# Two-layer conditioned transformer trunk with attention, windowed pooling and routed experts

A Trainium2 kernel in Tile, and a series of changes to it. Each change is traced through the code, then its result is given.

The kernel runs two layers over 256 tokens; each layer applies a mixer of attention and windowed pooling, a router, and sixteen experts taken in eight pairs. `Stream` loads weights over the SP queue into a ring of `NS` slots of 8 KiB in list order: `pump` issues tiles while fewer than `limit` are live, and `free` returns a tile and pumps again. Working tiles drawn by `slot()` share that ring, so `st.allow` lowers and raises the limit to leave room for them. The tensor engine does most products and the transposes into eight PSUM tiles of tag `ps`, and the vector, scalar and GpSimd engines do norms, softmax, rope, pooling and routing. Tile derives the semaphores and holds back each first write until a slot of its tag is free.

## The inputs

The reference program's inputs, by name, type and shape:

~~~text
x: float32 [1, 256, 1024]
c: float32 [1, 1024]
w_mod: float32 [2, 1024, 6144]
b_mod: float32 [2, 6144]
w_in: float32 [2, 1024, 2048]
w_pool: float32 [2, 4, 128, 128]
pool_scale: float32 [2, 512]
w_out: float32 [2, 1024, 1024]
ln1_g: float32 [2, 1024]
ln1_b: float32 [2, 1024]
w_router: float32 [1024, 16]
router_bias: float32 [16]
w_gate: float32 [2, 16, 1024, 512]
w_up: float32 [2, 16, 1024, 512]
w_down: float32 [2, 16, 512, 1024]
ln2_g: float32 [2, 1024]
ln2_b: float32 [2, 1024]
~~~

## The kernel

This version passes the check below.

~~~python
import math
from contextlib import ExitStack
import concourse.bass as bass
import concourse.tile as tile
from concourse import mybir
from concourse._compat import with_exitstack
F = mybir.dt.float32
BF = mybir.dt.bfloat16
FR = mybir.dt.float32r
I32 = mybir.dt.int32
AF = mybir.ActivationFunctionType
OP = mybir.AluOpType
AX = mybir.AxisListType
D = 1024
S = 256
DEPTH = 2
NH = 8
DH = 64
NE = 16
DE = 512
CAP = 64
NPAIR = NE // 2
WINDOWS = (2, 4, 8, 16)
ALPHA = (2 * DEPTH) ** 0.25
EPS = 1e-5
NEG = -1e30
NS = 20
SCRATCH = 2048
OFF = 1000.0
class Stream:
    def __init__(self, nc, pool, limit):
        self.nc, self.pool, self.limit = nc, pool, limit
        self.items, self.tiles = [], {}
        self.issued = 0
        self.live = 0
    def add(self, key, src):
        self.items.append((key, src))
    def pump(self):
        while self.issued < len(self.items) and self.live < self.limit:
            key, src = self.items[self.issued]
            self.issued += 1
            if callable(src):
                src()
                continue
            t = self.pool.tile([128, 2048], F, name="wr")
            v = t.rearrange("p (a b) -> p a b", a=src.shape[1])
            self.nc.sync.dma_start(v, src)
            self.tiles[key] = v
            self.live += 1
    def allow(self, limit):
        self.limit = limit
        self.pump()
    def get(self, key):
        return self.tiles[key]
    def free(self, key):
        del self.tiles[key]
        self.live -= 1
        self.pump()
@with_exitstack
def tile_trunk(ctx, tc, x, c, w_mod, b_mod, w_in, w_pool, pool_scale, w_out, ln1_g, ln1_b,
               w_router, router_bias, w_gate, w_up, w_down, ln2_g, ln2_b, rope_t, out):
    nc = tc.nc
    V, A, P, T = nc.vector, nc.scalar, nc.gpsimd, nc.tensor
    const = ctx.enter_context(tc.tile_pool(name="const", bufs=1))
    ring = ctx.enter_context(tc.tile_pool(name="ring", bufs=NS))
    big = ctx.enter_context(tc.tile_pool(name="big", bufs=1))
    s2p = ctx.enter_context(tc.tile_pool(name="s2p", bufs=7))
    prt = ctx.enter_context(tc.tile_pool(name="prt", bufs=1))
    s1p = ctx.enter_context(tc.tile_pool(name="s1p", bufs=3))
    tiny = ctx.enter_context(tc.tile_pool(name="tiny", bufs=2))
    psp = ctx.enter_context(tc.tile_pool(name="psp", bufs=8, space=bass.MemoryType.PSUM))
    ctx.enter_context(tc.manual_schedule())
    def ps():
        return psp.tile([128, 512], F, name="ps")
    def slot(dt=F):
        return ring.tile([128, 2048], dt, name="wr")
    def s2(n=512):
        return s2p.tile([128, 512], F, name="s2")[:, :n]
    st = Stream(nc, ring, 4)
    def add_mod(l, v):
        for q in range(4):
            st.add(("m", l, v, q), w_mod[l].rearrange("(p k) n -> p k n", k=8)
                   [:, 2 * q:2 * q + 2, v * D:(v + 1) * D])
    def add_in(l):
        w = w_in[l].rearrange("(k p) n -> p k n", p=128)
        for q in range(4):
            st.add(("in", l, "qk", q), w[:, 2 * q:2 * q + 2, 0:D])
        for i, nm in ((3, "p"), (2, "v")):
            for q in range(2):
                st.add(("in", l, nm, q), w[:, 4 * q:4 * q + 4, i * 512:(i + 1) * 512])
    def add_out(l):
        for q in (2, 3, 0, 1):
            st.add(("out", l, q), w_out[l].rearrange("(k p) n -> p k n", p=128)[:, 2 * q:2 * q + 2, :])
    def add_pair(l, i):
        for nm, w in (("g", w_gate), ("u", w_up), ("d", w_down)):
            for q in range(2):
                for e in (2 * i, 2 * i + 1):
                    src = w[l, e].rearrange("(p k) n -> p k n", p=128)
                    k = src.shape[1] // 2
                    st.add((nm, l, e, q), src[:, q * k:(q + 1) * k, :])
    xt = big.tile([128, 2, D], F, name="xt")
    wps = {}
    def load_wp(l):
        wps[l] = const.tile([128, 4, 128], F, name="wp", bufs=1)
        nc.sync.dma_start(wps[l], w_pool[l].rearrange("g c e -> c g e"))
    add_mod(0, 1)
    st.add("x", lambda: nc.sync.dma_start(xt, x[0].rearrange("(t p) d -> p t d", p=128)))
    add_mod(0, 0)
    for l in range(DEPTH):
        add_in(l)
        st.add(("wp", l), lambda l=l: load_wp(l))
        for v in (2, 4, 3):
            add_mod(l, v)
        add_out(l)
        add_mod(l, 5)
        if l + 1 < DEPTH:
            add_mod(l + 1, 1)
            add_mod(l + 1, 0)
        for i in range(NPAIR):
            add_pair(l, i)
    cc = const.tile([128, 8], F, name="cc")
    nc.sync.dma_start(cc, c.rearrange("a (p k) -> (a p) k", k=8))
    st.pump()
    condT = const.tile([128, 8, 32], F, name="condT")
    P.memset(condT, 0.0)
    th = tiny.tile([128, 8], F, name="th")
    A.activation(th, cc, AF.Tanh, scale=0.5)
    V.tensor_scalar(th, th, 0.5, 0.5, op0=OP.mult, op1=OP.add)
    V.tensor_mul(condT[:, :, 0], th, cc)
    NV = DEPTH * 6
    first = slot()
    brow, zt = first[:, 0:D], first[:, D:D + 512]
    A.dma_start(brow[0:NV], b_mod.rearrange("l (v d) -> (l v) d", d=D))
    norms = (ln1_g, ln1_b, ln2_g, ln2_b)
    P.memset(zt[0:32], 0.0)
    for j, a in enumerate(norms):
        A.dma_start(zt[4 * j:4 * j + 4], a.rearrange("l (n d) -> (l n) d", n=2))
    for j, v in enumerate((2, 5)):
        A.dma_start(zt[16 + 4 * j:20 + 4 * j], b_mod[:, v * D:(v + 1) * D].rearrange("l (n d) -> l n d", n=2))
    psrow = const.tile([8, 128], F, name="psrow")
    A.dma_start(psrow, pool_scale.rearrange("l (g p) -> (l g) p", p=128))
    cs = const.tile([128, 2, 16], F, name="cs")
    A.dma_start(cs, rope_t)
    wr = const.tile([128, 8, 32], F, name="wr_")
    P.memset(wr, 0.0)
    A.dma_start(wr[:, :, 0:NE], w_router.rearrange("(p k) e -> p k e", k=8))
    rb = const.tile([128, NE], F, name="rb")
    A.dma_start(rb, bass.AP(tensor=router_bias.tensor, offset=router_bias.offset, ap=[[0, 128], [1, NE]]))
    st.allow(NS - 1)
    jp = const.tile([128, 128], I32, name="jp")
    P.iota(jp, pattern=[[1, 128]], base=0, channel_multiplier=-1)
    ident = const.tile([128, 128], F, name="ident")
    V.tensor_scalar(ident, jp, 0.0, None, op0=OP.is_equal)
    mhalf = const.tile([128, 1], F, name="mhalf")
    V.memset(mhalf, -0.5)
    mask = const.tile([128, 128], F, name="mask")
    V.tensor_scalar(mask, jp, 0.0, NEG, op0=OP.is_gt, op1=OP.mult)
    tri = const.tile([128, 128], BF, name="tri")
    V.tensor_scalar(tri, jp, 0.0, None, op0=OP.is_gt)
    ones = const.tile([128, 128], BF, name="ones")
    V.memset(ones, 1.0)
    onesf = const.tile([128, 1], F, name="onesf")
    V.memset(onesf, 1.0)
    slots = const.tile([128, 128], F, name="slots")
    P.iota(slots, pattern=[[1, 128]], base=-int(OFF), channel_multiplier=0, allow_small_or_imprecise_dtypes=True)
    selm = const.tile([128, 2], F, name="selm")
    V.tensor_add(selm, ident[:, 0:64:32], ident[:, 64:128:32])
    sel16 = const.tile([128, 32], F, name="sel16")
    V.reduce_sum(sel16, ident.rearrange("p (j e) -> p e j", e=32), axis=AX.X)
    before = const.tile([128, 4, 4], F, name="before")
    V.memset(before, 0.0)
    for i in range(1, 4):
        V.memset(before[:, i, 0:i], 1.0)
    firstw = const.tile([128, 4], F, name="firstw")
    for g in range(4):
        V.memset(firstw[:, g:g + 1], 4.0 - g)
    rcnt = const.tile([128, 4, 16], F, name="rcnt")
    P.iota(rcnt, pattern=[[0, 4], [1, 16]], base=1, channel_multiplier=0, allow_small_or_imprecise_dtypes=True)
    for g, w in enumerate(WINDOWS):
        V.tensor_scalar(rcnt[:, g], rcnt[:, g], float(w), None, op0=OP.min)
    V.reciprocal(rcnt, rcnt)
    pscol = const.tile([128, 8], F, name="pscol")
    bcol = const.tile([128, 2, 8, 16], F, name="bcol")
    rowz = const.tile([128, 512], BF, name="rowz")
    selz = const.tile([128, 32], BF, name="selz")
    def bias_cols():
        t_ = ps()
        T.transpose(t_[:, 0:8], psrow, ident[0:8, 0:8])
        A.copy(pscol, t_[:, 0:8])
        b = ps()
        bv = b[:, 0:256].rearrange("p (m k r) -> p m k r", m=2, k=8)
        for k in range(8):
            T.transpose(bv[:, 0, k, 0:NV], brow[0:NV, k * 128:(k + 1) * 128], ident[0:NV, 0:NV])
            T.transpose(bv[:, 1, k, 0:NV], brow[0:NV, k::8], ident[0:NV, 0:NV])
        A.copy(bcol[:, :, :, 0:NV], bv[:, :, :, 0:NV])
    def row_parts():
        z = ps()
        id3 = s2(96)
        V.tensor_copy(id3[0:32].rearrange("p (g r) -> p g r", g=3), ident[0:32, None, 0:32].to_broadcast([32, 3, 32]))
        T.matmul(z[0:96], id3[0:32], zt[0:32], start=True, stop=True)
        zr, zb = s2(), s2p.tile([128, 512], BF, name="s2")
        P.memset(rowz, 0.0)
        V.tensor_copy(zb[0:96], z[0:96])
        V.tensor_copy(rowz[0:32], zb[0:32])
        V.tensor_sub(zr[0:96], z[0:96], zb[0:96])
        V.tensor_copy(zb[0:96], zr[0:96])
        V.tensor_copy(rowz[32:64], zb[32:64])
        V.tensor_sub(zr[0:96], zr[0:96], zb[0:96])
        V.tensor_copy(rowz[64:96], zr[64:96])
        V.tensor_add(selz, ident[:, 0:32], ident[:, 32:64])
        V.tensor_add(selz, selz, ident[:, 64:96])
    colt = {}
    gb = {}
    macc = {}
    def mod_mm(l, v):
        acc = ps()
        for q in range(4):
            w = st.get(("m", l, v, q))
            for kk in range(2):
                for n in range(2):
                    j = 2 * kk + n
                    T.matmul(acc[32 * j:32 * j + 32, :], condT[:, 2 * q + kk, :], w[:, kk, n * 512:(n + 1) * 512],
                             start=(q == 0), stop=(q == 3))
            st.free(("m", l, v, q))
        macc[l, v] = acc
    def mod_fin(l, v):
        acc = macc.pop((l, v))
        part = prt.tile([128, 512], F, name="part")
        V.tensor_copy(part, acc)
        if v == 5:
            spread(l, v, [(selm[:, n:n + 1], part) for n in range(2)])
            return
        b = ps()
        for k in range(4):
            T.transpose(b[:, k * 128:(k + 1) * 128], part[:, k * 128:(k + 1) * 128], ident)
        col = const.tile([128, 8], F, name=f"col{v}", bufs=2)
        V.reduce_sum(col.rearrange("p (n k) -> p n k", n=2),
                     b.rearrange("p (k o n r) -> p n k o r", k=4, o=2, n=2)[:, :, :, :, 0], axis=AX.X)
        V.scalar_tensor_tensor(col, col, 1.0 if v == 1 else 0.0, bcol[:, 0, :, 6 * l + v], op0=OP.add, op1=OP.add)
        colt[l, v] = col
    def spread(l, v, parts):
        t = big.tile([128, D], F, name="gb")
        for n, (sel, src) in enumerate(parts):
            b = ps()
            r = 16 + 4 * (2, 5).index(v) + 2 * l + n
            T.matmul(b, sel.to_broadcast([128, 128]), src, start=True, stop=False)
            T.matmul(b, selz[:, r:r + 1].to_broadcast([128, 128]), rowz, start=False, stop=True)
            A.copy(t[:, n * 512:(n + 1) * 512], b)
        gb[l, v] = t
    def mod_dve(l, v, acc):
        for q in range(4):
            w = st.get(("m", l, v, q))
            for kk in range(2):
                k = 2 * q + kk
                if k == 0:
                    V.tensor_scalar(acc, w[:, kk], condT[:, k, 0:1], None, op0=OP.mult)
                else:
                    V.scalar_tensor_tensor(acc, w[:, kk], condT[:, k, 0:1], acc, op0=OP.mult, op1=OP.add)
            st.free(("m", l, v, q))
    def mod_dve_fin(l, v, acc):
        if v == 2:
            spread(l, v, [(onesf, acc[:, n * 512:(n + 1) * 512]) for n in range(2)])
            return
        col = const.tile([128, 8], F, name=f"col{v}", bufs=2)
        for h in range(2):
            b = ps()
            for k in range(4):
                T.transpose(b[:, k * 128:(k + 1) * 128], acc[:, 4 * h + k::8], ident)
            V.reduce_sum(col[:, 4 * h:4 * h + 4], b.rearrange("p (k r) -> p k r", k=4), axis=AX.X)
        V.scalar_tensor_tensor(col, col, 1.0 if v == 4 else 0.0, bcol[:, 1, :, 6 * l + v], op0=OP.add, op1=OP.add)
        colt[l, v] = col
    def stats(src):
        b = tiny.tile([128, 2, 6], F, name="bn")
        for h in range(2):
            V.bn_stats(b[:, h, :], src[:, h * 512:(h + 1) * 512])
        return stats_end(b)
    def stats_end(b):
        mv = tiny.tile([128, 2], F, name="mv")
        V.bn_aggr(mv, b)
        rs = tiny.tile([128, 1], F, name="rs")
        V.tensor_scalar_add(rs, mv[:, 1:2], EPS)
        P.tensor_tensor(rs, rs, mhalf, op=OP.pow)
        return mv, rs
    def plain(dst, src):
        mv, rs = stats(src)
        V.tensor_scalar(dst, src, mv[:, 0:1], rs, op0=OP.subtract, op1=OP.mult)
    def affine(dst, src, tmp, G, B, st_=None):
        mv, rs = st_ or stats(src)
        V.scalar_tensor_tensor(tmp, src, mv[:, 0:1], G, op0=OP.subtract, op1=OP.mult)
        V.scalar_tensor_tensor(dst, tmp, rs, B, op0=OP.mult, op1=OP.add)
    def norm_rows(l, j):
        w = slot()
        ts = [w[:, 0:D], w[:, D:2 * D]]
        for i, t in enumerate(ts):
            for n in range(2):
                r = 4 * (j + i) + 2 * l + n
                b = ps()
                T.matmul(b, selz[:, r:r + 1].to_broadcast([128, 128]), rowz, start=True, stop=True)
                A.copy(t[:, n * 512:(n + 1) * 512], b)
        return ts
    def enter(l, t, hT, xn):
        plain(xn[:, t], xt[:, t])
        for h in range(2):
            b = ps()
            for k in range(4):
                kk = 4 * h + k
                T.transpose(b[:, k * 128:(k + 1) * 128], xn[:, t, kk * 128:(kk + 1) * 128], ident)
            for k in range(4):
                kk = 4 * h + k
                o, i = hT[:, kk, t * 128:(t + 1) * 128], b[:, k * 128:(k + 1) * 128]
                if h and t:
                    V.tensor_scalar(o, i, colt[l, 1][:, kk:kk + 1], colt[l, 0][:, kk:kk + 1], op0=OP.mult, op1=OP.add)
                else:
                    A.activation(o, i, AF.Identity, scale=colt[l, 1][:, kk:kk + 1], bias=colt[l, 0][:, kk:kk + 1])
    def mixer(l, hT, xn, ready):
        pq = [[ps(), ps()] for _ in range(2)]
        for t in range(2):
            ready(t)
            for q in range(4):
                w = st.get(("in", l, "qk", q))
                for kk in range(2):
                    for n in range(2):
                        k = 2 * q + kk
                        T.matmul(pq[t][n], hT[:, k, t * 128:(t + 1) * 128], w[:, kk, n * 512:(n + 1) * 512],
                                 start=(k == 0), stop=(k == 7))
                if t:
                    st.free(("in", l, "qk", q))
        acc2 = slot()
        acc = {2: acc2[:, 0:D], 4: acc2[:, D:2 * D]}
        mod_dve(l, 2, acc[2])
        acc3 = slot()
        acc[3] = acc3[:, 0:D]
        if l:
            mod_dve(l, 4, acc[4])
            mod_dve(l, 3, acc[3])
        qk = big.tile([128, 2, D], F, name="xn")
        for t in range(2):
            A.activation(qk[:, t, 0:512], pq[t][0], AF.Copy, scale=DH ** -0.5)
            A.copy(qk[:, t, 512:1024], pq[t][1])
        rope(qk)
        if not l:
            mod_dve(l, 4, acc[4])
        pp = [ps(), ps()]
        for q in range(2):
            w = st.get(("in", l, "p", q))
            for kk in range(4):
                k = 4 * q + kk
                for g in range(4):
                    T.matmul(pp[g // 2][:, (g % 2) * 256:(g % 2) * 256 + 256], w[:, kk, g * 128:(g + 1) * 128], hT[:, k, :],
                             start=(k == 0 and g % 2 == 0), stop=(k == 7), skip_group_check=True)
            st.free(("in", l, "p", q))
        zw = slot()
        pz = zw[:, 0:1088].rearrange("p (g s) -> p g s", g=4)
        SB = zw[:, 1088:1904].rearrange("p (g s) -> p g s", g=3)
        SA = slot()[:, 0:1088].rearrange("p (g s) -> p g s", g=4)
        P.memset(pz[:, :, 0:16], 0.0)
        for t in range(2):
            A.copy(pz[:, 2 * t:2 * t + 2, 16:272], pp[t].rearrange("p (g s) -> p g s", g=2))
        pr = pool(pz, SA, SB)
        w = slot()
        qT = w[:, 0:D].rearrange("p (c s) -> p c s", c=4)
        kT = w[:, D:2 * D].rearrange("p (c s) -> p c s", c=4)
        T0 = w[:, 0:D].rearrange("p (h s) -> p h s", h=8)
        for t in range(2):
            for n, dst in ((0, qT), (1, kT)):
                b = ps()
                for cq in range(4):
                    T.transpose(b[:, cq * 128:(cq + 1) * 128], qk[:, t, n * 512 + cq * 128:n * 512 + (cq + 1) * 128], ident)
                (A.copy if n else V.tensor_copy)(dst[:, :, t * 128:(t + 1) * 128], b.rearrange("p (c s) -> p c s", c=4))
        b0 = [ps(), ps()]
        for cq in range(4):
            for o in range(2):
                T.matmul(b0[o][:, cq * 128:(cq + 1) * 128], qT[64 * o:64 * o + 64, cq, 0:128],
                         kT[64 * o:64 * o + 64, cq, 0:128], start=True, stop=True)
        b1 = [[ps(), ps()] for _ in range(2)]
        for cq in range(4):
            for o in range(2):
                T.matmul(b1[cq // 2][o][:, (cq % 2) * 256:(cq % 2) * 256 + 256], qT[64 * o:64 * o + 64, cq, 128:256],
                         kT[64 * o:64 * o + 64, cq, :], start=True, stop=True)
        pv = [ps(), ps()]
        for q in range(2):
            w = st.get(("in", l, "v", q))
            for kk in range(4):
                k = 4 * q + kk
                for t in range(2):
                    T.matmul(pv[t], hT[:, k, t * 128:(t + 1) * 128], w[:, kk, :], start=(k == 0), stop=(k == 7))
            st.free(("in", l, "v", q))
        def softmax(Pt, bk, n, nh):
            nm = tiny.tile([128, 2, 4], F, name="nm", bufs=3)
            sm = tiny.tile([128, 4, 2], F, name="sm", bufs=3)
            for o in range(2):
                v = bk[o].rearrange("p (c s) -> p c s", c=nh)
                V.tensor_add(v[:, :, n - 128:n], v[:, :, n - 128:n], mask[:, None, :].to_broadcast([128, nh, 128]))
                V.tensor_reduce(nm[:, o, 0:nh], v, axis=AX.X, op=OP.max, negate=True)
                for c_ in range(nh):
                    A.activation(Pt[:, c_, o], v[:, c_], AF.Exp, bias=nm[:, o, c_:c_ + 1], accum_out=sm[:, c_, o:o + 1])
            return sm
        def normal(eng, Pt, sm, n, nh):
            V.reciprocal(sm[:, 0:nh], sm[:, 0:nh])
            eng.tensor_mul(Pt, Pt, sm[:, 0:nh, :, None].to_broadcast([128, nh, 2, n]))
        w = slot()
        vt = w[:, 0:D].rearrange("p (t d) -> p t d", t=2)
        P0 = w[:, D:2 * D].rearrange("p (c o s) -> p c o s", c=4, o=2)
        sm0 = softmax(P0, b0, 128, 4)
        normal(V, P0, sm0, 128, 4)
        w = slot()
        P1 = [w[:, hf * D:(hf + 1) * D].rearrange("p (c o s) -> p c o s", c=2, o=2) for hf in range(2)]
        for hf in range(2):
            sm1 = softmax(P1[hf], b1[hf], 256, 2)
            normal(V, P1[hf], sm1, 256, 2)
        for t in range(2):
            A.copy(vt[:, t], pv[t])
        if not l:
            mod_dve(l, 3, acc[3])
        catT = big.tile([128, 8, S], F, name="hT")
        P0h = P0.rearrange("p c o s -> p (c o) s")
        for j in range(2):
            b = ps()
            for hh in range(4):
                T.transpose(b[:, hh * 128:(hh + 1) * 128], P0h[:, 4 * j + hh], ident)
            A.copy(T0[:, 4 * j:4 * j + 4], b.rearrange("p (h s) -> p h s", h=4))
        b = ps()
        for cq in range(4):
            for o in range(2):
                h = 2 * cq + o
                T.matmul(b[64 * o:64 * o + 64, cq * 128:(cq + 1) * 128], vt[:, 0, h * 64:(h + 1) * 64], T0[:, h],
                         start=True, stop=True, skip_group_check=True)
        A.copy(catT[:, 0:4, 0:128], b.rearrange("p (c s) -> p c s", c=4))
        pool_out(l, pr, catT)
        py = [[ps(), ps()] for _ in range(2)]
        def out_mm(t):
            for n in range(2):
                for q in (2, 3, 0, 1):
                    w = st.get(("out", l, q))
                    for kk in range(2):
                        k = 2 * q + kk
                        T.matmul(py[t][n], catT[:, k, t * 128:(t + 1) * 128], w[:, kk, n * 512:(n + 1) * 512],
                                 start=(q == 2 and kk == 0), stop=(q == 1 and kk == 1))
                    if t == 1 and n == 1:
                        st.free(("out", l, q))
        out_mm(0)
        mod_dve_fin(l, 2, acc[2])
        for hf in range(2):
            T1 = [s2().rearrange("p (h s) -> p h s", h=4) for _ in range(2)]
            Ph = P1[hf].rearrange("p c o s -> p (c o) s")
            for j in range(2):
                b = ps()
                for hh in range(4):
                    T.transpose(b[:, hh * 128:(hh + 1) * 128], Ph[:, hh, j * 128:(j + 1) * 128], ident)
                A.copy(T1[j], b.rearrange("p (h s) -> p h s", h=4))
            b = ps()
            for c2 in range(2):
                for j in range(2):
                    for o in range(2):
                        hh = 2 * c2 + o
                        h = 4 * hf + hh
                        T.matmul(b[64 * o:64 * o + 64, c2 * 128:(c2 + 1) * 128], vt[:, j, h * 64:(h + 1) * 64], T1[j][:, hh],
                                 start=(j == 0), stop=(j == 1), skip_group_check=True)
            A.copy(catT[:, 2 * hf:2 * hf + 2, 128:256], b[:, 0:256].rearrange("p (c s) -> p c s", c=2))
        mod_dve_fin(l, 4, acc[4])
        mod_dve_fin(l, 3, acc[3])
        st.allow(NS - 4)
        G, B = norm_rows(l, 0)
        sc2, sh2, g1 = colt[l, 4], colt[l, 3], gb[l, 2]
        wrp = const.tile([128, 8, 32], F, name="wrp", bufs=1)
        P.tensor_mul(wrp, wr, sc2[:, :, None].to_broadcast([128, 8, 32]))
        w = slot()
        xn2 = [w[:, t * D:(t + 1) * D] for t in range(2)]
        xnT = slot().rearrange("p (k s) -> p k s", k=8)
        def norms_of(t):
            z = xn2[t]
            bn = tiny.tile([128, 2, 6], F, name="bn")
            for n in range(2):
                c0 = slice(n * 512, (n + 1) * 512)
                V.tensor_mul(z[:, c0], py[t][n], g1[:, c0])
                V.scalar_tensor_tensor(z[:, c0], xt[:, t, c0], ALPHA, z[:, c0], op0=OP.mult, op1=OP.add)
                V.bn_stats(bn[:, n, :], z[:, c0])
            affine(xt[:, t], z, z, G, B, stats_end(bn))
            plain(z, xt[:, t])
        def turn(t):
            for h in range(2):
                b = ps()
                for k in range(4):
                    T.transpose(b[:, k * 128:(k + 1) * 128], xn2[t][:, 4 * h + k::8], ident)
                A.copy(xnT[:, 4 * h:4 * h + 4, t * 128:(t + 1) * 128], b.rearrange("p (k s) -> p k s", k=4))
        out_mm(1)
        norms_of(0)
        bb = ps()
        for k in range(8):
            j = k % 4
            T.matmul(bb[32 * j:32 * j + 32, 0:1], wr[:, k, :], sh2[:, k:k + 1], start=(k < 4), stop=(k >= 4))
        rbias = const.tile([128, 1], F, name="rbias", bufs=1)
        A.copy(rbias, bb[:, 0:1])
        turn(0)
        mod_mm(l, 5)
        norms_of(1)
        turn(1)
        bl = ps()
        for k in range(8):
            j = k % 4
            T.matmul(bl[32 * j:32 * j + 32, 0:S], wrp[:, k, :], xnT[:, k, :], start=(k < 4), stop=(k >= 4))
        rpart = s2(S)
        A.activation(rpart, bl[:, 0:S], AF.Identity, bias=rbias)
        xh = big.tile([128, 2, D], FR, name="hT")
        xl = big.tile([128, 2, D], FR, name="xn")
        def split():
            for t in range(2):
                A.copy(xh[:, t], xn2[t])
            for t in range(2):
                P.tensor_sub(xl[:, t], xn2[t], xh[:, t].bitcast(F))
        return xh, xl, rpart, split
    def rope(qk):
        for t in range(2):
            r = qk[:, t].rearrange("p (h d) -> p h d", d=DH)
            x1, x2 = r[:, :, 0:8], r[:, :, 8:16]
            co = cs[:, t:t + 1, 0:8].to_broadcast([128, 16, 8])
            si = cs[:, t:t + 1, 8:16].to_broadcast([128, 16, 8])
            tm = s2().rearrange("p (a h d) -> p a h d", a=4, d=8)
            V.tensor_mul(tm[:, 0], x1, co)
            V.tensor_mul(tm[:, 1], x2, si)
            V.tensor_mul(tm[:, 2], x2, co)
            V.tensor_mul(tm[:, 3], x1, si)
            V.tensor_sub(x1, tm[:, 0], tm[:, 1])
            V.tensor_add(x2, tm[:, 2], tm[:, 3])
    def pool(pz, SA, SB):
        P.tensor_add(SA[:, :, 1:272], pz[:, :, 1:272], pz[:, :, 0:271])
        P.tensor_add(SB[:, :, 3:272], SA[:, 1:4, 3:272], SA[:, 1:4, 1:270])
        P.tensor_add(SA[:, 2:4, 7:272], SB[:, 1:3, 7:272], SB[:, 1:3, 3:268])
        P.tensor_add(SB[:, 2, 16:272], SA[:, 3, 16:272], SA[:, 3, 8:264])
        res = []
        for g, w in enumerate(WINDOWS):
            s_ = SB[:, g - 1] if g % 2 else SA[:, g]
            P.tensor_mul(s_[:, 16:32], s_[:, 16:32], rcnt[:, g])
            P.tensor_scalar(s_[:, 32:272], s_[:, 32:272], 1.0 / w, 0.0, op0=OP.mult, op1=OP.add)
            P.tensor_sub(s_[:, 16:272], s_[:, 16:272], pz[:, g, 16:272])
            res.append(s_[:, 16:272])
        return res
    def pool_out(l, res, catT):
        wp = wps[l]
        for g2 in range(2):
            b = ps()
            for i in range(2):
                g = 2 * g2 + i
                T.matmul(b[:, i * 256:(i + 1) * 256], wp[:, g, :], res[g], start=True, stop=True)
            for i in range(2):
                g = 2 * g2 + i
                A.activation(catT[:, 4 + g, :], b[:, i * 256:(i + 1) * 256], AF.Identity,
                             scale=pscol[:, 4 * l + g:4 * l + g + 1])
    def router(l, rpart, split):
        pl = ps()
        lg = pl[:, 0:32].rearrange("p (t e) -> p t e", t=2)
        for t in range(2):
            T.matmul(lg[:, t], rpart[:, t * 128:(t + 1) * 128], sel16[:, 0:NE], start=True, stop=True)
        mod_fin(l, 5)
        if l + 1 < DEPTH:
            mod_mm(l + 1, 1)
        def tn(shape, name, dt=F):
            return tiny.tile([128] + shape, dt, name=name, bufs=1)
        mx = tn([2], "r_mx")
        sm = tn([2], "r_sm")
        V.tensor_reduce(mx, lg, axis=AX.X, op=OP.max, negate=True)
        ex = tn([2, 16], "r_ex")
        for t in range(2):
            A.activation(ex[:, t], lg[:, t], AF.Exp, bias=mx[:, t:t + 1], accum_out=sm[:, t:t + 1])
        split()
        V.reciprocal(sm, sm)
        se = tn([8, 4], "r_se")
        sv = se.rearrange("p (t g) e -> p t (g e)", t=2)
        V.tensor_mul(sv, ex, sm[:, :, None].to_broadcast([128, 2, 16]))
        V.tensor_add(sv, sv, rb[:, None, :].to_broadcast([128, 2, 16]))
        gt = tn([8, 4, 4], "r_gt")
        eq = tn([8, 4, 4], "r_eq")
        si = se[:, :, :, None].to_broadcast([128, 8, 4, 4])
        sj = se[:, :, None, :].to_broadcast([128, 8, 4, 4])
        V.tensor_tensor(gt, sj, si, op=OP.is_gt)
        V.tensor_tensor(eq, sj, si, op=OP.is_equal)
        V.tensor_mul(eq, eq, before[:, None, :, :].to_broadcast([128, 8, 4, 4]))
        V.tensor_add(gt, gt, eq)
        rk = tn([8, 4], "r_rk")
        V.reduce_sum(rk, gt, axis=AX.X)
        tp = tn([8, 4], "r_tp")
        V.scalar_tensor_tensor(tp, rk, 1.5, se, op0=OP.is_lt, op1=OP.mult)
        gs = tn([2, 4], "r_gs")
        V.reduce_sum(gs.rearrange("p t g -> p (t g)"), tp, axis=AX.X)
        gm = tn([2], "r_gm")
        V.reduce_max(gm, gs, axis=AX.X)
        fg = tn([2, 4], "r_fg")
        V.tensor_tensor(fg, gs, gm[:, :, None].to_broadcast([128, 2, 4]), op=OP.is_equal)
        V.tensor_mul(fg, fg, firstw[:, None, :].to_broadcast([128, 2, 4]))
        V.reduce_max(gm, fg, axis=AX.X)
        V.tensor_tensor(fg, fg, gm[:, :, None].to_broadcast([128, 2, 4]), op=OP.is_equal)
        M = tn([2, 16], "r_M", BF)
        V.scalar_tensor_tensor(M.rearrange("p t (g e) -> p (t g) e", g=4), rk, 1.5,
                               fg.rearrange("p t g -> p (t g)")[:, :, None].to_broadcast([128, 8, 4]),
                               op0=OP.is_lt, op1=OP.mult)
        pb = ps()
        pos = pb[:, 0:32].rearrange("p (t e) -> p t e", t=2)
        T.matmul(pos[:, 0], tri, M[:, 0], start=True, stop=True)
        T.matmul(pos[:, 1], ones, M[:, 0], start=True, stop=False)
        T.matmul(pos[:, 1], tri, M[:, 1], start=False, stop=True)
        pc = ps()
        T.matmul(pc[:, 0:16], ones, M[:, 0], start=True, stop=False)
        T.matmul(pc[:, 0:16], ones, M[:, 1], start=False, stop=True)
        posm = tn([2, 16], "r_posm")
        V.scalar_tensor_tensor(posm, M, -OFF, pos, op0=OP.mult, op1=OP.add)
        if l + 1 < DEPTH:
            mod_mm(l + 1, 0)
        def rest():
            gates = tn([2, 16], "r_gates")
            V.tensor_mul(gates, ex, M)
            V.reduce_sum(mx, gates, axis=AX.X)
            V.reciprocal(mx, mx)
            V.tensor_scalar(mx, mx, 0.5, None, op0=OP.mult)
            V.tensor_mul(gates, gates, mx[:, :, None].to_broadcast([128, 2, 16]))
            cnt = tiny.tile([128, 17], I32, name="r_cnt", bufs=1)
            V.tensor_copy(cnt[:, 0:16], pc[:, 0:16])
            V.reduce_max(cnt[:, 16:17], pc[:, 0:16], axis=AX.X)
            return gates, cnt
        return posm, rest
    def experts(l, xh, xl, posm, rest):
        sc2, sh2 = colt[l, 4], colt[l, 3]
        XE, GC, STt, GU, ACT, AT, O = {}, {}, {}, {}, {}, {}, {}
        SX = {}
        def onehot(i):
            e0 = 2 * i
            Sx = s2p.tile([128, 2, 4, 64], FR, name="s2")
            V.tensor_tensor(Sx, slots[:, None, None, 0:64].to_broadcast([128, 2, 4, 64]),
                            posm[:, :, e0:e0 + 4, None].to_broadcast([128, 2, 4, 64]), op=OP.is_equal)
            SX[i] = Sx
        def gather(i):
            Sx = SX[i]
            xe = slot().rearrange("p (k s) -> p k s", k=8)
            for h in range(4):
                b = ps()
                for k in range(2):
                    n = 0
                    for t in range(2):
                        for xs in (xh, xl):
                            T.matmul(b[:, k * 256:(k + 1) * 256], xs[:, t, 2 * h + k::8],
                                     Sx[:, t].rearrange("p e s -> p (e s)"), start=(n == 0), stop=(n == 3))
                            n += 1
                for k in range(2):
                    kk = 2 * h + k
                    o = xe[:, kk]
                    if h % 2:
                        V.tensor_scalar(o, b[:, k * 256:(k + 1) * 256], sc2[:, kk:kk + 1], sh2[:, kk:kk + 1],
                                        op0=OP.mult, op1=OP.add)
                    else:
                        A.activation(o, b[:, k * 256:(k + 1) * 256], AF.Identity, scale=sc2[:, kk:kk + 1],
                                     bias=sh2[:, kk:kk + 1])
            XE[i] = XE[i + 1] = xe
        def scatter(i):
            e0 = 2 * i
            Sg = s2().rearrange("p (t e s) -> p t e s", t=2, e=4)
            V.tensor_mul(Sg, SX[i].bitcast(F), gates[:, :, e0:e0 + 4, None].to_broadcast([128, 2, 4, 64]))
            for j in range(2):
                b = ps()
                for t in range(2):
                    T.transpose(b[:, t * 128:(t + 1) * 128], Sg[:, t, 2 * j:2 * j + 2].rearrange("p e s -> p (e s)"), ident)
                so = s1p.tile([128, S], FR, name="sT", bufs=3)
                V.tensor_scalar(so, b[:, 0:S], 0.0, None, op0=OP.is_gt)
                gc = tiny.tile([128, 1], F, name="gc", bufs=3)
                V.reduce_sum(gc, b[:, 0:S], axis=AX.X)
                STt[i + j], GC[i + j] = so, gc
        def gate_up(i):
            bs = {}
            for nm in ("g", "u"):
                bs[nm] = ps()
                for q in range(2):
                    for kk in range(4):
                        for j in range(2):
                            c0 = 128 * (i % 2) + 64 * j
                            T.matmul(bs[nm][64 * j:64 * j + 64, :], XE[i][:, 4 * q + kk, c0:c0 + 64],
                                     st.get((nm, l, 2 * i + j, q))[:, kk, :], start=(q == 0 and kk == 0),
                                     stop=(q == 1 and kk == 3))
                    for j in range(2):
                        st.free((nm, l, 2 * i + j, q))
            GU[i] = bs
        def silu(i):
            bs = GU.pop(i)
            th = s2()
            A.activation(th, bs["g"], AF.Tanh, scale=0.5)
            V.scalar_tensor_tensor(th, th, 1.0, bs["g"], op0=OP.add, op1=OP.mult)
            a = s2()
            V.tensor_mul(a, th, bs["u"])
            ACT[i] = a
        def act_t(i):
            b = ps()
            for k in range(4):
                T.transpose(b[:, k * 128:(k + 1) * 128], ACT[i][:, k::4], ident)
            a = s2().rearrange("p (k s) -> p k s", k=4)
            A.copy(a, b.rearrange("p (k s) -> p k s", k=4))
            AT[i] = a
        def down(i):
            bo = [ps(), ps()]
            for q in range(2):
                for kk in range(2):
                    k = 2 * q + kk
                    for n in range(2):
                        for j in range(2):
                            T.matmul(bo[n][64 * j:64 * j + 64, :], AT[i][:, k, 64 * j:64 * j + 64],
                                     st.get(("d", l, 2 * i + j, q))[:, kk, n * 512:(n + 1) * 512],
                                     start=(k == 0), stop=(k == 3))
                for j in range(2):
                    st.free(("d", l, 2 * i + j, q))
            w = slot(FR)
            oh, ol = w[:, 0:D], w[:, D:2 * D]
            for n in range(2):
                c0 = slice(n * 512, (n + 1) * 512)
                o = s2()
                V.scalar_tensor_tensor(o, bo[n], GC[i], g2[:, c0], op0=OP.mult, op1=OP.mult)
                A.copy(oh[:, c0], o)
                V.tensor_sub(ol[:, c0], o, oh[:, c0].bitcast(F))
            O[i] = (oh, ol)
        def combine(i):
            for t in range(2):
                for n in range(2):
                    c0 = slice(n * 512, (n + 1) * 512)
                    b = ps()
                    for j, o in enumerate(O[i]):
                        T.matmul(b, STt[i][:, t * 128:(t + 1) * 128], o[:, c0], start=(j == 0), stop=(j == 1))
                    V.tensor_add(xt[:, t, c0], xt[:, t, c0], b)
        g2 = gb[l, 5]
        st.allow(NS - 1)
        onehot(0)
        gather(0)
        gates, cnt = rest()
        for t in range(2):
            A.activation(xt[:, t], xt[:, t], AF.Copy, scale=ALPHA)
        for i in range(NPAIR):
            if i == NPAIR - 1:
                st.allow(NS - 5)
                nrm = norm_rows(l, 2)
            gate_up(i)
            if i == 0:
                st.allow(NS - 2)
                scatter(0)
                if l + 1 < DEPTH:
                    mod_fin(l + 1, 1)
                    mod_fin(l + 1, 0)
            silu(i)
            if i:
                combine(i - 1)
            if i % 2 and i + 1 < NPAIR:
                onehot(i + 1)
                gather(i + 1)
                act_t(i)
                scatter(i + 1)
            else:
                act_t(i)
            down(i)
        combine(NPAIR - 1)
        w_ = slot()
        w0, w1 = w_[:, 0:D], w_[:, D:2 * D]
        xo = slot()[:, 0:D]
        def over(e, base, n):
            pe = tiny.tile([128, 2], F, name="o_pe", bufs=1)
            V.tensor_scalar(pe, posm[:, :, e], -float(base), None, op0=OP.add)
            Sx = s2p.tile([128, 2, 128], FR, name="s2")
            V.tensor_tensor(Sx[:, :, 0:n], slots[:, None, 0:n].to_broadcast([128, 2, n]),
                            pe[:, :, None].to_broadcast([128, 2, n]), op=OP.is_equal)
            Sg = s2(256).rearrange("p (t s) -> p t s", t=2)
            V.tensor_mul(Sg[:, :, 0:n], Sx[:, :, 0:n].bitcast(F), gates[:, :, e, None].to_broadcast([128, 2, n]))
            xe = xo.rearrange("p (k s) -> p k s", k=8)
            for h in range(2):
                b = ps()
                for k in range(4):
                    m = 0
                    for t in range(2):
                        for xs in (xh, xl):
                            T.matmul(b[:, k * 128:k * 128 + n], xs[:, t, 4 * h + k::8], Sx[:, t, 0:n],
                                     start=(m == 0), stop=(m == 3))
                            m += 1
                for k in range(4):
                    kk = 4 * h + k
                    V.tensor_scalar(xe[:, kk, 0:n], b[:, k * 128:k * 128 + n], sc2[:, kk:kk + 1], sh2[:, kk:kk + 1],
                                    op0=OP.mult, op1=OP.add)
            b = ps()
            for t in range(2):
                T.transpose(b[0:n, t * 128:(t + 1) * 128], Sg[:, t, 0:n], ident)
            sg = s2(S)
            V.tensor_copy(sg[0:n], b[0:n, 0:S])
            bs = []
            for w in (w_gate, w_up):
                acc = ps()
                for q in range(4):
                    t_ = (w0, w1)[q % 2].rearrange("p (k n) -> p k n", k=2)
                    P.dma_start(t_, w[l, e].rearrange("(p k) n -> p k n", p=128)[:, 2 * q:2 * q + 2, :])
                    for kk in range(2):
                        k = 2 * q + kk
                        T.matmul(acc[0:n, :], xe[:, k, 0:n], t_[:, kk, :], start=(k == 0), stop=(k == 7))
                bs.append(acc)
            th = s2()
            A.activation(th[0:n], bs[0][0:n], AF.Tanh, scale=0.5)
            V.scalar_tensor_tensor(th[0:n], th[0:n], 1.0, bs[0][0:n], op0=OP.add, op1=OP.mult)
            a = s2()
            V.tensor_mul(a[0:n], th[0:n], bs[1][0:n])
            b = ps()
            for k in range(4):
                T.transpose(b[:, k * 128:k * 128 + n], a[0:n, k::4], ident[0:n, 0:n])
            aT = s2().rearrange("p (k s) -> p k s", k=4)
            V.tensor_copy(aT[:, :, 0:n], b.rearrange("p (k s) -> p k s", k=4)[:, :, 0:n])
            bo = [ps(), ps()]
            for k in range(4):
                t_ = (w0, w1)[k % 2]
                P.dma_start(t_, w_down[l, e].rearrange("(p k) n -> p k n", p=128)[:, k, :])
                for m in range(2):
                    T.matmul(bo[m][0:n, :], aT[:, k, 0:n], t_[:, m * 512:(m + 1) * 512], start=(k == 0), stop=(k == 3))
            o = xo
            for m in range(2):
                V.tensor_mul(o[0:n, m * 512:(m + 1) * 512], bo[m][0:n], g2[0:n, m * 512:(m + 1) * 512])
            for t in range(2):
                for m in range(2):
                    b = ps()
                    T.matmul(b, sg[0:n, t * 128:(t + 1) * 128], o[0:n, m * 512:(m + 1) * 512], start=True, stop=True)
                    V.tensor_add(xt[:, t, m * 512:(m + 1) * 512], xt[:, t, m * 512:(m + 1) * 512], b)
        most = nc.values_load(cnt[0:1, 16:17], min_val=0, max_val=S)
        with tc.If(most > CAP):
            for e in range(NE):
                ce = nc.values_load(cnt[0:1, e:e + 1], min_val=0, max_val=S)
                with tc.If(ce > CAP):
                    over(e, CAP, 128)
                    with tc.If(ce > CAP + 128):
                        over(e, CAP + 128, S - CAP - 128)
        return nrm
    mod_mm(0, 1)
    bias_cols()
    for l in range(DEPTH):
        hT = big.tile([128, 8, S], F, name="hT")
        xn = big.tile([128, 2, D], F, name="xn")
        if l == 0:
            mod_mm(0, 0)
            mod_fin(0, 1)
            mod_fin(0, 0)
            def ready(t):
                enter(0, t, hT, xn)
                if t:
                    row_parts()
        else:
            def ready(t):
                affine(xt[:, t], xt[:, t], xn[:, t], *nrm)
                enter(l, t, hT, xn)
        st.allow(NS - 7)
        xh, xl, rpart, split = mixer(l, hT, xn, ready)
        r = router(l, rpart, split)
        nrm = experts(l, xh, xl, *r)
    w = slot()
    for t in range(2):
        affine(xt[:, t], xt[:, t], w[:, t * D:(t + 1) * D], *nrm)
        nc.sync.dma_start(out[0, t * 128:(t + 1) * 128, :], xt[:, t])
_INS = ["x", "c", "w_mod", "b_mod", "w_in", "w_pool", "pool_scale", "w_out", "ln1_g", "ln1_b", "w_router",
        "router_bias", "w_gate", "w_up", "w_down", "ln2_g", "ln2_b"]
def _rope_table():
    import numpy as np
    inv = np.float32(500000.0) ** (-(np.arange(8, dtype=np.float32) * np.float32(2.0) / np.float32(16)))
    ang = np.arange(S, dtype=np.float32)[:, None] * inv[None, :].astype(np.float32)
    t = np.concatenate([np.cos(ang), np.sin(ang)], axis=1).astype(np.float32)
    return np.ascontiguousarray(t.reshape(2, 128, 16).transpose(1, 0, 2))
def kernel(**inputs):
    import numpy as _np
    import concourse.bacc as _bacc
    import concourse.tile as _tile
    from concourse import mybir as _mybir
    from concourse.bass_utils import run_bass_kernel_spmd as _run
    nc = _bacc.Bacc("TRN2", target_bir_lowering=False, num_devices=1, dynamic_dma_scratch_size=SCRATCH)
    arrays, args = {}, []
    inputs = dict(inputs)
    inputs["rope"] = _rope_table()
    for name in _INS + ["rope"]:
        a = _np.ascontiguousarray(inputs[name])
        arrays[f"in_{name}_dram"] = a
        args.append(nc.dram_tensor(f"in_{name}_dram", a.shape, _mybir.dt.from_np(a.dtype), kind="ExternalInput").ap())
    args.append(nc.dram_tensor("out_0_dram", (1, S, D), _mybir.dt.float32, kind="ExternalOutput").ap())
    with _tile.TileContext(nc) as tc:
        tile_trunk(tc, *args)
    r = _run(nc, [arrays], core_ids=[0])
    return r.results[0]["out_0_dram"]
~~~

## The check

Each version is built for the chip and then run in the instruction-level simulator with its race detector on. The run must end, and the outputs must be finite and agree with the reference within bounds. A version can fail by a data race (a PSUM bank conflict among them), a semaphore race, a deadlock, NaN or inf, wrong values, a read of memory that it has not written, or a refusal by the build. The simulator fills memory that was never written with NaN and refuses most reads of bytes that still belong to an earlier tile. Tile gives a tile its slot at its first write; tiles of one tag take their slots in the order in which the code first writes them, while other ready work may be reordered; a deadlock over slots is found when the kernel is built.

## Change 1, to the kernel above

~~~diff
--- before.py
+++ after.py
@@ -24,8 +24,7 @@
 ALPHA = (2 * DEPTH) ** 0.25
 EPS = 1e-5
 NEG = -1e30
-NS = 20
-SCRATCH = 2048
+NS = 18
 OFF = 1000.0
 class Stream:
     def __init__(self, nc, pool, limit):
@@ -76,7 +75,7 @@
         return ring.tile([128, 2048], dt, name="wr")
     def s2(n=512):
         return s2p.tile([128, 512], F, name="s2")[:, :n]
-    st = Stream(nc, ring, 4)
+    st = Stream(nc, ring, NS - 1)
     def add_mod(l, v):
         for q in range(4):
             st.add(("m", l, v, q), w_mod[l].rearrange("(p k) n -> p k n", k=8)
@@ -128,10 +127,10 @@
     V.tensor_scalar(th, th, 0.5, 0.5, op0=OP.mult, op1=OP.add)
     V.tensor_mul(condT[:, :, 0], th, cc)
     NV = DEPTH * 6
-    first = slot()
-    brow, zt = first[:, 0:D], first[:, D:D + 512]
+    brow = slot()[:, 0:D]
     A.dma_start(brow[0:NV], b_mod.rearrange("l (v d) -> (l v) d", d=D))
     norms = (ln1_g, ln1_b, ln2_g, ln2_b)
+    zt = prt.tile([128, 512], F, name="part")
     P.memset(zt[0:32], 0.0)
     for j, a in enumerate(norms):
         A.dma_start(zt[4 * j:4 * j + 4], a.rearrange("l (n d) -> (l n) d", n=2))
@@ -146,7 +145,6 @@
     A.dma_start(wr[:, :, 0:NE], w_router.rearrange("(p k) e -> p k e", k=8))
     rb = const.tile([128, NE], F, name="rb")
     A.dma_start(rb, bass.AP(tensor=router_bias.tensor, offset=router_bias.offset, ap=[[0, 128], [1, NE]]))
-    st.allow(NS - 1)
     jp = const.tile([128, 128], I32, name="jp")
     P.iota(jp, pattern=[[1, 128]], base=0, channel_multiplier=-1)
     ident = const.tile([128, 128], F, name="ident")
@@ -862,7 +860,7 @@
     import concourse.tile as _tile
     from concourse import mybir as _mybir
     from concourse.bass_utils import run_bass_kernel_spmd as _run
-    nc = _bacc.Bacc("TRN2", target_bir_lowering=False, num_devices=1, dynamic_dma_scratch_size=SCRATCH)
+    nc = _bacc.Bacc("TRN2", target_bir_lowering=False, num_devices=1)
     arrays, args = {}, []
     inputs = dict(inputs)
     inputs["rope"] = _rope_table()
~~~

The change cuts the ring from 20 slots to 18, drops the explicit DMA scratch size, lets the weight stream hold NS - 1 tiles from the start, and moves zt from brow's slot to a prt tile named part. Two things are to be checked: whether 17 streamed tiles and brow fit the ring together, and whether row_parts can finish reading zt before mod_fin(0, 1) needs the single part buffer.

`st.pump()` runs before `brow = slot()[:, 0:D]` with the limit at `NS - 1`, so 17 streamed tiles are written first and `brow` takes slot 18 of 18. Each `st.free` in `mod_mm` issues one tile for one given back, and the sum stays 18. The last reads of `brow` are the transposes in `bias_cols`, right behind `mod_mm(0, 1)`. The ring holds both.

`zt` carries the name `part`, as does the tile in `mod_fin`, and `prt` has `bufs=1`. `P.memset(zt[0:32], 0.0)` takes the one slot. `V.tensor_copy(part, acc)` in `mod_fin(0, 1)` needs it next, and must wait until `T.matmul(z[0:96], id3[0:32], zt[0:32], start=True, stop=True)` has read `zt`.

That matmul stands in `row_parts`, called from `ready(1)`, and is the first write of a `ps` tile. Tiles of one tag are first written in code order, so `b` of `mod_fin(0, 1)` must be written before it, by a transpose that reads `part`. The copy waits for the matmul, the matmul for the transpose, and the transpose for the copy: a deadlock.

Verdict: it deadlocks.

Result: the version deadlocked.

~~~text
DeadlockException: Deadlock detected!
Tile part_260 (needed by I-261, InstTensorCopy from kernel.py::227) is waiting for a slot of tag 'part' (without tag= or offset=, a tile's tag is its name) of pool 'prt' (bufs=1); all of that tag's slots are held by part_129.
If the tiles on a line above must be live at the same time, raise bufs= for their tag or give some of them another tag.
  line 872, in kernel: with _tile.TileContext(nc) as tc:
~~~

## Change 2, to the kernel above

~~~diff
--- before.py
+++ after.py
@@ -128,10 +128,10 @@
     V.tensor_scalar(th, th, 0.5, 0.5, op0=OP.mult, op1=OP.add)
     V.tensor_mul(condT[:, :, 0], th, cc)
     NV = DEPTH * 6
-    first = slot()
-    brow, zt = first[:, 0:D], first[:, D:D + 512]
+    brow = slot()[:, 0:D]
     A.dma_start(brow[0:NV], b_mod.rearrange("l (v d) -> (l v) d", d=D))
     norms = (ln1_g, ln1_b, ln2_g, ln2_b)
+    zt = prt.tile([128, 512], F, name="part")
     P.memset(zt[0:32], 0.0)
     for j, a in enumerate(norms):
         A.dma_start(zt[4 * j:4 * j + 4], a.rearrange("l (n d) -> (l n) d", n=2))
~~~

The change gives brow a ring slot of its own and places zt in the prt pool under the name part, which mod_fin also uses. Two things are to be checked: whether the last read of zt, in row_parts, can complete before mod_fin(0, 1) must write its own part, and whether brow's slot and the NS - 1 streamed tiles fit the ring together.

`prt` is opened with `bufs=1`, and both `zt` and the tile of `mod_fin` are named `part`. The first write of the name is `P.memset(zt[0:32], 0.0)`, so `zt` holds 1 slot of 1. It is given back after its last reader, `T.matmul(z[0:96], id3[0:32], zt[0:32], start=True, stop=True)` in `row_parts`. `ready(t)` calls `row_parts` only when `t` is 1, inside `mixer`, while `mod_fin(0, 1)` is called before `mixer`.

So `V.tensor_copy(part, acc)` waits for that matmul. The matmul is the first write of `z`, a `ps` tile, and tiles of a tag are first written in code order; `b` of `mod_fin(0, 1)` comes earlier. The first write of `b` transposes `part`, which the waiting copy has yet to fill. Three steps wait on one another, however many of the eight `ps` slots are free, and the build meets a deadlock at the copy.

The ring is no obstacle: `brow` is one tile, `st.allow(NS - 1)` permits 19, and together they fill 20 of 20 until `bias_cols` has read `brow`.

Verdict: it deadlocks.

Result: the version deadlocked.

~~~text
DeadlockException: Deadlock detected!
Tile part_264 (needed by I-265, InstTensorCopy from kernel.py::229) is waiting for a slot of tag 'part' (without tag= or offset=, a tile's tag is its name) of pool 'prt' (bufs=1); all of that tag's slots are held by part_100.
If the tiles on a line above must be live at the same time, raise bufs= for their tag or give some of them another tag.
  line 874, in kernel: with _tile.TileContext(nc) as tc:
~~~

## Change 3, to the kernel above

~~~diff
--- before.py
+++ after.py
@@ -862,7 +862,7 @@
     import concourse.tile as _tile
     from concourse import mybir as _mybir
     from concourse.bass_utils import run_bass_kernel_spmd as _run
-    nc = _bacc.Bacc("TRN2", target_bir_lowering=False, num_devices=1, dynamic_dma_scratch_size=SCRATCH)
+    nc = _bacc.Bacc("TRN2", target_bir_lowering=False, num_devices=1)
     arrays, args = {}, []
     inputs = dict(inputs)
     inputs["rope"] = _rope_table()
~~~

The change removes dynamic_dma_scratch_size=SCRATCH from the Bacc call, so the scratch takes its default size while NS stays at 20. Two things are to be checked: whether the descriptors of the P.dma_start loads in over fit the scratch reserved, and whether 20 ring slots and all other SBUF pools fit in the partition space left beside the default scratch.

The only DMA loads issued by GpSimd are the two `P.dma_start` lines in `over`; all others go out on `nc.sync` or `A`. Their shapes do not change. The Bacc call asked for a scratch of 2048 bytes, and without the argument the scratch is the 16 KiB per partition that the Trainium skill's SBUF page subtracts on trn2. The descriptors gain room, so this place holds.

That page leaves 208 KiB of 224 for tiles. Pools are opened in the order `const`, `ring`, `big`, `s2p`. The `const` tiles sum to a little over 11 KiB, among them `wp` with 2 and `condT`, `wr`, `wrp`, `bcol` and `rowz` with 1 each. `ring` has `NS` = 20 slots of 2048 four-byte elements, 160 KiB. `big` holds `xt`, `xn` and `hT` at 8 KiB and `gb` at 4, 28 KiB.

Together these are over 199 KiB, and less than 9 KiB remains. `s2p` asks for 7 tiles of 2 KiB, 14 KiB, so the build cannot place it and refuses the kernel.

Verdict: the build refuses it.

Result: the version was refused by the build.

~~~text
ValueError: Not enough space for pool "s2p" with 14 kb per partition, max_allocated=0 in MemoryType.SB. There was 8.6875 kb per partition left
  Pool allocated at kernel.py:67
  line 875, in kernel: tile_trunk(tc, *args)
~~~

## Change 4, to the kernel above

~~~diff
--- before.py
+++ after.py
@@ -24,8 +24,7 @@
 ALPHA = (2 * DEPTH) ** 0.25
 EPS = 1e-5
 NEG = -1e30
-NS = 20
-SCRATCH = 2048
+NS = 18
 OFF = 1000.0
 class Stream:
     def __init__(self, nc, pool, limit):
@@ -862,7 +861,7 @@
     import concourse.tile as _tile
     from concourse import mybir as _mybir
     from concourse.bass_utils import run_bass_kernel_spmd as _run
-    nc = _bacc.Bacc("TRN2", target_bir_lowering=False, num_devices=1, dynamic_dma_scratch_size=SCRATCH)
+    nc = _bacc.Bacc("TRN2", target_bir_lowering=False, num_devices=1)
     arrays, args = {}, []
     inputs = dict(inputs)
     inputs["rope"] = _rope_table()
~~~

The change cuts the ring from 20 slots to 18 and lets the DMA scratch take its default size. Two things are to be checked: whether 18 ring slots and the other pools fit in SBUF beside the default scratch, and whether each st.get in mixer and experts finds its tile already issued under the smaller limits, with a ring slot free for every slot() call.

`ring` takes 18 slots of 8 KiB, 144 KiB. `big` adds 28, `const` a little over 11, `s2p` 14, `prt` 2, `s1p` 3 and `tiny` under 3: about 205 KiB. The SBUF page of the Trainium skill leaves 208 KiB beside a 16 KiB scratch, so every pool fits.

`experts` frees keys in list order. `mixer` departs from it only by using modulation tiles while the four `p` and `v` tiles wait; a limit of 11 leaves seven for the others, more than the four `out` tiles that are held together, so each `get` finds its key.

In `mixer`, `st.allow(NS - 7)` gives 11 streamed tiles, and `acc2`, `acc3`, `zw`, `SA` and three `w` make 18. Before it, `first` stands beside 17 until `row_parts` has read it. Under `NS - 4`, 14 stand beside the tile of `norm_rows(l, 0)`, `xn2` and `xnT`. In `experts`, 17 stand beside `xe`, then 16 beside `xe` and the tile of `down`. At `norm_rows(l, 2)` of layer 0 these 18 are all taken. Its scalar copies wait, but its four `ps` tiles and the two of `gate_up` are six of eight, so the matmuls of `gate_up` go on. Under `NS - 5` their first three frees issue nothing, and the copies get a slot. After the last pair at most 13 stand beside that tile, `w_` and `xo`.

Verdict: it passes the check.

Result: the version passed the check.

## Change 5, on top of change 4

~~~diff
--- before.py
+++ after.py
@@ -75,7 +75,7 @@
         return ring.tile([128, 2048], dt, name="wr")
     def s2(n=512):
         return s2p.tile([128, 512], F, name="s2")[:, :n]
-    st = Stream(nc, ring, 4)
+    st = Stream(nc, ring, NS - 1)
     def add_mod(l, v):
         for q in range(4):
             st.add(("m", l, v, q), w_mod[l].rearrange("(p k) n -> p k n", k=8)
@@ -127,10 +127,10 @@
     V.tensor_scalar(th, th, 0.5, 0.5, op0=OP.mult, op1=OP.add)
     V.tensor_mul(condT[:, :, 0], th, cc)
     NV = DEPTH * 6
-    first = slot()
-    brow, zt = first[:, 0:D], first[:, D:D + 512]
+    brow = slot()[:, 0:D]
     A.dma_start(brow[0:NV], b_mod.rearrange("l (v d) -> (l v) d", d=D))
     norms = (ln1_g, ln1_b, ln2_g, ln2_b)
+    zt = prt.tile([128, 512], F, name="part")
     P.memset(zt[0:32], 0.0)
     for j, a in enumerate(norms):
         A.dma_start(zt[4 * j:4 * j + 4], a.rearrange("l (n d) -> (l n) d", n=2))
~~~

The change starts the weight stream at a limit of NS - 1 instead of 4, gives brow its own ring slot, and moves zt into the prt pool's part tile. Two things are to be checked: whether mod_fin(0, 1) can obtain the one part buffer without waiting on PE work that comes after it, and whether 17 streamed tiles leave brow a ring slot.

`zt` is now `prt.tile([128, 512], F, name="part")`, the same name and pool as the tile in `mod_fin`, and `prt` has `bufs=1`. `P.memset(zt[0:32], 0.0)` is the earlier first write and occupies the buffer. The last read of `zt` is `T.matmul(z[0:96], id3[0:32], zt[0:32], start=True, stop=True)` in `row_parts`, reached through `ready(1)` inside `mixer`.

`mod_fin(0, 1)` runs before `mixer`. Its `V.tensor_copy(part, acc)` finds 0 of 1 buffers free and depends on that PE matmul. The matmul makes the first write of `z`, a `ps` tile, and first writes of one tag follow code order, so `b` of `mod_fin(0, 1)` must be written before `z`. Its first write is a transpose of `part`, which needs the copy. The copy needs the matmul, the matmul needs the transpose, the transpose needs the copy: the circle is closed, and the build ends in a deadlock.

In the ring, 17 streamed tiles are written at `st.pump()` and `brow` is the eighteenth of 18. `bias_cols` reads `brow` before `mod_fin` begins, so that place holds.

Verdict: it deadlocks.

Result: the version deadlocked.

~~~text
DeadlockException: Deadlock detected!
Tile part_260 (needed by I-261, InstTensorCopy from kernel.py::228) is waiting for a slot of tag 'part' (without tag= or offset=, a tile's tag is its name) of pool 'prt' (bufs=1); all of that tag's slots are held by part_129.
If the tiles on a line above must be live at the same time, raise bufs= for their tag or give some of them another tag.
  line 873, in kernel: with _tile.TileContext(nc) as tc:
~~~

## Change 6, on top of change 4

~~~diff
--- before.py
+++ after.py
@@ -75,7 +75,7 @@
         return ring.tile([128, 2048], dt, name="wr")
     def s2(n=512):
         return s2p.tile([128, 512], F, name="s2")[:, :n]
-    st = Stream(nc, ring, 4)
+    st = Stream(nc, ring, NS - 1)
     def add_mod(l, v):
         for q in range(4):
             st.add(("m", l, v, q), w_mod[l].rearrange("(p k) n -> p k n", k=8)
@@ -145,7 +145,6 @@
     A.dma_start(wr[:, :, 0:NE], w_router.rearrange("(p k) e -> p k e", k=8))
     rb = const.tile([128, NE], F, name="rb")
     A.dma_start(rb, bass.AP(tensor=router_bias.tensor, offset=router_bias.offset, ap=[[0, 128], [1, NE]]))
-    st.allow(NS - 1)
     jp = const.tile([128, 128], I32, name="jp")
     P.iota(jp, pattern=[[1, 128]], base=0, channel_multiplier=-1)
     ident = const.tile([128, 128], F, name="ident")
~~~

The change starts the weight stream at a limit of NS - 1 instead of 4 and deletes the later st.allow(NS - 1). Two things are to be checked: whether first can take a ring slot after 17 streamed tiles and keep it until row_parts reads zt, and whether the tiles still live after st.allow(NS - 7) leave slots for acc2, acc3 and the rest of mixer.

`st.pump()` now issues 17 tiles before `first = slot()`: eight for `mod_mm(0, 1)` and `mod_mm(0, 0)`, four `qk`, two `p`, two `v` and one of `("m", 0, 2, q)`. The entries for `x` and `wp` are callables that write `xt` and a `const` tile, outside the ring. `first` takes slot 18 of 18. The two `mod_mm` calls free eight tiles and each free issues one, so the sum stays 18. The next `slot()` tile is `acc2`, written after `ready(1)` has called `row_parts`, so nothing asks for a nineteenth slot while `zt` is still unread.

`st.allow(NS - 7)` sets the limit to 11 while 17 are live, so it issues nothing. The four `qk` frees bring 17 to 13; `acc2` makes 14. The four frees in `mod_dve(l, 2, acc[2])` reach 11 and hold it there. `acc2`, `acc3`, `zw`, `SA` and three `w` are seven, and 11 + 7 = 18. The deleted `st.allow(NS - 1)` would have set the 17 already in force, so later counts do not move.

Verdict: it passes the check.

Result: the version passed the check.

## Change 7, on top of change 6

~~~diff
--- before.py
+++ after.py
@@ -24,7 +24,8 @@
 ALPHA = (2 * DEPTH) ** 0.25
 EPS = 1e-5
 NEG = -1e30
-NS = 18
+NS = 20
+SCRATCH = 2048
 OFF = 1000.0
 class Stream:
     def __init__(self, nc, pool, limit):
~~~

The change raises the ring from 18 slots to 20 and defines SCRATCH = 2048 again, leaving the Bacc call as it stands. Two things are to be checked: whether 20 ring slots and the other pools fit in SBUF beside the DMA scratch that the Bacc call reserves, and whether first finds a ring slot beside the 19 tiles that the stream issues at the start.

The Bacc call reads `num_devices=1)` and passes no scratch size; the new line `SCRATCH = 2048` is read nowhere. The scratch is therefore the 16 KiB that the Trainium skill's SBUF page takes from 224 KiB per partition, which leaves 208 KiB.

`NS` = 20 makes `ring` 20 slots of 8 KiB, 160 KiB, where the version it starts from used 144. `const`, opened first, sums to a little over 11 KiB. `big` needs 28 KiB: 8 each for `xt`, `xn` and `hT`, and 4 for `gb`. These three pools use over 199 KiB. The fourth, `s2p`, has `bufs=7` of 512 four-byte elements, 14 KiB, and less than 9 KiB is left for it. The pool cannot be placed, and the build stops there.

By count the other place would hold: the stream's limit is `NS - 1` = 19, `first` is the twentieth tile, and the ring has 20 slots. It is never put to use, since the ring and the pools after it do not fit together.

Verdict: the build refuses it.

Result: the version was refused by the build.

~~~text
ValueError: Not enough space for pool "s2p" with 14 kb per partition, max_allocated=0 in MemoryType.SB. There was 8.6875 kb per partition left
  Pool allocated at kernel.py:67
  line 874, in kernel: tile_trunk(tc, *args)
~~~
